# A change to a kernel

A Trainium2 kernel in Tile. Each change is traced through the code before it is run; then its result is given, and at the end why.

## The reference

~~~python
import math
import jax, jax.numpy as jnp
from jax import lax
import numpy as np
D_MODEL = 1024
BATCH = 1
SEQ = 512
DEPTH = 1
MIX_WIDTH = D_MODEL
POOL_WIDTH = MIX_WIDTH // 2
SGU_WIDTH = MIX_WIDTH - POOL_WIDTH
POOL_WINDOWS = (2, 4, 8, 16)
N_POOL_GROUPS = len(POOL_WINDOWS)
POOL_GROUP_DIM = POOL_WIDTH // N_POOL_GROUPS
SGU_HEADS = 4
SGU_HEAD_DIM = SGU_WIDTH // SGU_HEADS
SGU_CHUNK = 128
IN_WIDTH = POOL_WIDTH + 2 * SGU_WIDTH
PEER_HEADS = 8
PEER_N_KEYS = 128
PEER_N_EXPERTS = PEER_N_KEYS * PEER_N_KEYS
PEER_D_QUERY = 256
PEER_D_HALF = PEER_D_QUERY // 2
PEER_TOPK = 16
PEER_TOKEN_BLOCK = 128
NORM_EPS = 1e-6
kernel_name = "hybrid_pool_sgu_peer_block"
def _rmsnorm(x, g):
    xf = x.astype(jnp.float32)
    inv = lax.rsqrt(jnp.mean(xf * xf, axis=-1, keepdims=True) + NORM_EPS)
    return (xf * inv).astype(x.dtype) * g
def _layernorm(x, g, b):
    xf = x.astype(jnp.float32)
    mu = jnp.mean(xf, axis=-1, keepdims=True)
    var = jnp.mean(jnp.square(xf - mu), axis=-1, keepdims=True)
    return ((xf - mu) * lax.rsqrt(var + NORM_EPS)).astype(x.dtype) * g + b
def _pool_mixer(p, w_pool, pool_scale):
    B, S, _ = p.shape
    pg = p.reshape(B, S, N_POOL_GROUPS, POOL_GROUP_DIM)
    cs = jnp.cumsum(pg.astype(jnp.float32), axis=1)
    t = jnp.arange(S)
    means = []
    for g, win in enumerate(POOL_WINDOWS):
        c = cs[:, :, g]
        lag = jnp.pad(c, ((0, 0), (win, 0), (0, 0)))[:, :S]
        cnt = jnp.minimum(t + 1, win).astype(jnp.float32)[None, :, None]
        means.append((c - lag) / cnt)
    mean = jnp.stack(means, axis=2)
    d = (mean - pg.astype(jnp.float32)).astype(p.dtype)
    out = jnp.einsum('bsgc,gcd->bsgd', d, w_pool) * pool_scale
    return out.reshape(B, S, POOL_WIDTH)
def _spatial_gating(u, v, ln_g, ln_b, w_s, b_s):
    B, S, _ = u.shape
    nc = S // SGU_CHUNK
    u = u.reshape(B, nc, SGU_CHUNK, SGU_HEADS, SGU_HEAD_DIM)
    v = v.reshape(B, nc, SGU_CHUNK, SGU_HEADS, SGU_HEAD_DIM)
    v = _layernorm(v, ln_g, ln_b)
    mask = jnp.tril(jnp.ones((SGU_CHUNK, SGU_CHUNK), dtype=bool))
    w = jnp.where(mask[None], w_s, jnp.zeros_like(w_s))
    mixed = jnp.einsum('hts,bnshc->bnthc', w, v) + b_s.T[None, None, :, :, None]
    return (u * mixed).reshape(B, S, SGU_WIDTH)
def _peer(h, w_q, keys, u_tab, v_tab):
    B, S, D = h.shape
    T = B * S
    xs = h.reshape(T // PEER_TOKEN_BLOCK, PEER_TOKEN_BLOCK, D)
    def block(xc):
        q = (xc @ w_q).reshape(PEER_TOKEN_BLOCK, PEER_HEADS, 2, PEER_D_HALF)
        s = jnp.einsum('chpd,pkd->chpk', q, keys)
        s1, i1 = lax.top_k(s[:, :, 0], PEER_TOPK)
        s2, i2 = lax.top_k(s[:, :, 1], PEER_TOPK)
        cand = (s1[..., :, None] + s2[..., None, :]).reshape(PEER_TOKEN_BLOCK, PEER_HEADS, PEER_TOPK * PEER_TOPK)
        cv, ci = lax.top_k(cand, PEER_TOPK)
        a = jnp.take_along_axis(i1, ci // PEER_TOPK, axis=-1)
        b = jnp.take_along_axis(i2, ci % PEER_TOPK, axis=-1)
        expert = (a * PEER_N_KEYS + b).reshape(PEER_TOKEN_BLOCK, PEER_HEADS * PEER_TOPK)
        gate = jax.nn.softmax(cv.astype(jnp.float32), axis=-1).astype(xc.dtype)
        gate = gate.reshape(PEER_TOKEN_BLOCK, PEER_HEADS * PEER_TOPK)
        u_sel = jnp.take(u_tab, expert, axis=0)
        v_sel = jnp.take(v_tab, expert, axis=0)
        act = jax.nn.gelu(jnp.einsum('cd,ckd->ck', xc, u_sel), approximate=False)
        return jnp.einsum('ck,ckd->cd', gate * act, v_sel)
    out = lax.map(block, xs)
    return out.reshape(B, S, D)
def setup_inputs(seed: int = 0) -> dict:
    key = jax.random.key(seed)
    ks = jax.random.split(key, 20)
    f32 = jnp.float32
    L = DEPTH
    def nrm(k, shape, scale):
        return jax.random.normal(k, shape, f32) * scale
    def gain(k, shape):
        return 1.0 + 0.02 * jax.random.normal(k, shape, f32)
    return {
        "x": jax.random.normal(ks[0], (BATCH, SEQ, D_MODEL), f32),
        "norm_mix": gain(ks[1], (L, D_MODEL)),
        "w_in": nrm(ks[2], (L, D_MODEL, IN_WIDTH), D_MODEL ** -0.5),
        "pool_w": nrm(ks[3], (L, N_POOL_GROUPS, POOL_GROUP_DIM, POOL_GROUP_DIM), POOL_GROUP_DIM ** -0.5),
        "pool_scale": gain(ks[4], (L, N_POOL_GROUPS, POOL_GROUP_DIM)),
        "sgu_ln_g": gain(ks[5], (L, SGU_HEADS, SGU_HEAD_DIM)),
        "sgu_ln_b": nrm(ks[6], (L, SGU_HEADS, SGU_HEAD_DIM), 0.02),
        "sgu_w": nrm(ks[7], (L, SGU_HEADS, SGU_CHUNK, SGU_CHUNK), SGU_CHUNK ** -0.5),
        "sgu_b": gain(ks[8], (L, SGU_HEADS, SGU_CHUNK)),
        "out_norm_pool": gain(ks[9], (L, POOL_WIDTH)),
        "out_norm_sgu": gain(ks[10], (L, SGU_WIDTH)),
        "w_out": nrm(ks[11], (L, MIX_WIDTH, D_MODEL), MIX_WIDTH ** -0.5),
        "norm_ffn": gain(ks[12], (L, D_MODEL)),
        "peer_wq": nrm(ks[13], (L, D_MODEL, PEER_HEADS * PEER_D_QUERY), D_MODEL ** -0.5),
        "peer_keys": nrm(ks[14], (L, 2, PEER_N_KEYS, PEER_D_HALF), PEER_D_HALF ** -0.5),
        "peer_u": nrm(ks[15], (L, PEER_N_EXPERTS, D_MODEL), D_MODEL ** -0.5),
        "peer_v": nrm(ks[16], (L, PEER_N_EXPERTS, D_MODEL), PEER_TOPK ** -0.5),
        "norm_final": gain(ks[17], (D_MODEL,)),
    }
def reference(x, norm_mix, w_in, pool_w, pool_scale, sgu_ln_g, sgu_ln_b, sgu_w, sgu_b,
              out_norm_pool, out_norm_sgu, w_out, norm_ffn, peer_wq, peer_keys, peer_u, peer_v,
              norm_final):
    for l in range(DEPTH):
        h = _rmsnorm(x, norm_mix[l])
        z = h @ w_in[l]
        p = z[..., :POOL_WIDTH]
        gz = jax.nn.gelu(z[..., POOL_WIDTH:], approximate=False)
        gu = gz[..., :SGU_WIDTH]
        gv = gz[..., SGU_WIDTH:]
        a_out = _pool_mixer(p, pool_w[l], pool_scale[l])
        b_out = _spatial_gating(gu, gv, sgu_ln_g[l], sgu_ln_b[l], sgu_w[l], sgu_b[l])
        mixed = jnp.concatenate([_rmsnorm(a_out, out_norm_pool[l]),
                                 _rmsnorm(b_out, out_norm_sgu[l])], axis=-1)
        x = x + mixed @ w_out[l]
        h2 = _rmsnorm(x, norm_ffn[l])
        x = x + _peer(h2, peer_wq[l], peer_keys[l], peer_u[l], peer_v[l])
    return _rmsnorm(x, norm_final)
_drawn_inputs = setup_inputs
def setup_inputs(seed=0):
    import zlib
    import numpy as np
    out = dict(_drawn_inputs(seed))
    spreads = {}
    factors = {'norm_mix': 2.708,
     'pool_scale': 13.423,
     'sgu_ln_g': 32.23,
     'sgu_ln_b': 31.297,
     'sgu_b': 24.341,
     'out_norm_pool': 13.339,
     'out_norm_sgu': 12.338,
     'norm_ffn': 14.993,
     'norm_final': 8.3}
    for name, (base, spread) in spreads.items():
        noise = np.random.default_rng([zlib.crc32(name.encode()), seed]).standard_normal(out[name].shape)
        drawn = base * np.exp(spread * noise) if base else spread * noise
        out[name] = __import__('jax').numpy.asarray(drawn.astype(out[name].dtype))
    for name, factor in factors.items():
        out[name] = (out[name] * factor).astype(out[name].dtype)
    return out
~~~

## The kernel

This version passes the check below. Parts that the changes do not touch are left out, as marked.

~~~python
from contextlib import ExitStack
import concourse.bass as bass
import concourse.tile as tile
from concourse import mybir
from concourse._compat import with_exitstack
F32 = mybir.dt.float32
F32R = mybir.dt.float32r
BF16 = mybir.dt.bfloat16
I32 = mybir.dt.int32
U32 = mybir.dt.uint32
AF = mybir.ActivationFunctionType
OP = mybir.AluOpType
AX = mybir.AxisListType
PSUM = bass.MemoryType.PSUM
DRAM = bass.MemoryType.DRAM
P = 128
SEQ = 512
D = 1024
NB = D // P
NT = SEQ // P
HEADS = 8
TOPK = 16
NKEYS = 128
EPS = 1e-6
NEG = -3.0e38
GROUPS = [(0, 1, 16), (1, 1, 8), (2, 1, 5), (3, 1, 4), (4, 1, 3), (5, 3, 2), (8, 8, 1)]
NCAND = sum(m * n for _, m, n in GROUPS)
# ... lines 28 to 39 stand in the diff
@with_exitstack
def hybrid_block(ctx, tc, A):
    nc = tc.nc
    V, S, G, T = nc.vector, nc.scalar, nc.gpsimd, nc.tensor
    ctx.enter_context(tc.manual_schedule())
    def bcast(ap, n):
        return bass.AP(tensor=ap.tensor, offset=ap.offset, ap=[[0, P], [1, n]])
    keep = ctx.enter_context(tc.tile_pool(name="keep", bufs=1))
    strm = ctx.enter_context(tc.tile_pool(name="strm", bufs=1))
    dram = ctx.enter_context(tc.tile_pool(name="dram", bufs=1, space=DRAM))
    def kt(shape, dt, name):
        return keep.tile(shape, dt, name=name)
    units = []
    for i in range(12):
# ... lines 54 to 61 stand in the diff
        if i and i % 2 == 0:
# ... lines 63 to 72 stand in the diff
        where[k, a] = len(units)
# ... lines 74 to 98 stand in the diff
    def mm(out, l, r, start, stop):
# ... lines 100 to 122 stand in the diff
    ident = kt([P, P], F32, "ident")
# ... lines 124 to 130 stand in the diff
        def et(shape, dt, name, **k):
# ... lines 132 to 140 stand in the diff
        for d in range(NB):
            xr = et([P, SEQ], F32, "xr", bufs=4)
            nc.sync.dma_start(xr, A["xT"][:, d])
            if d % 2 == 0:
                load_to(d // 2 + 1)
# ... lines 146 to 191 stand in the diff
                    c = slice(j * SEQ, (j + 1) * SEQ)
                    for t in range(NT):
                        s = slice(t * P, (t + 1) * P)
                        mm(pb[t], xhi[:, d, s], wh[:, c], d == 0, False)
                        mm(pb[t], xhi[:, d, s], wl[:, c], False, False)
                        mm(pb[t], xlo[:, d, s], wh[:, c], False, d == NB - 1)
            for t in range(NT):
                evac(t, pb[t])
        gv, pp, gu, dT = e1[:, 0], e1[:, 1], e2[:, 0], e2[:, 1]
        proj(W_IN, lambda t, b: S.activation(gv[:, t], b, AF.Gelu, scale=inv1[:, t:t + 1]))
# ... lines 202 to 211 stand in the diff
        rsqrt(rln, vln, 1.0, ep)
        for t in range(NT):
            for h in range(4):
                s = gv[:, t, h * P:(h + 1) * P]
                V.tensor_scalar(s, s, mv[:, t, h, 0:1], rln[:, t, h:h + 1], op0=OP.subtract,
# ... lines 217 to 275 stand in the diff
                c = slice(j * SEQ, (j + 1) * SEQ)
                for t in range(NT):
                    s = slice(t * P, (t + 1) * P)
                    mm(pb[t], mhi[:, d, s], wh[:, c], k + j == 0, False)
                    mm(pb[t], mhi[:, d, s], wl[:, c], False, False)
                    mm(pb[t], mlo[:, d, s], wh[:, c], False, 2 * k + j == NB - 1)
        for t in range(NT):
            V.tensor_add(x2[t][:, :SEQ], x2[t][:, :SEQ], pb[t])
        split_to(W_OUT + 8)
        wu = [(hi.pop(W_OUT + 4 + k), lo.pop(W_OUT + 4 + k)) for k in range(4)]
        ss2 = et([P, NT], F32, "ss2")
        iv2 = et([P, NT], F32, "iv2")
        hns = {}
        def h2_norm(t):
            S.activation(junk, x2[t], AF.Square, accum_out=ss2[:, t:t + 1])
            rsqrt(iv2[:, t:t + 1], ss2[:, t:t + 1], D, ep)
            hn = h2nat if t == 0 else et([P, D], F32, "hn", bufs=2)
            V.scalar_tensor_tensor(hn, x2[t], iv2[:, t:t + 1], nff, op0=OP.mult, op1=OP.mult)
            hns[t] = hn
        def h2_trans(t):
            hn = hns[t]
            for q in range(2):
                b = bank([P, 4, P])
                for j in range(4):
                    d = 4 * q + j
                    T.transpose(b[:, j], hn[:, d * P:(d + 1) * P], ident)
# ... lines 302 to 308 stand in the diff
                wh, wl = wu[k]
                for j in range(2):
                    d = order[2 * k + j]
                    c = slice(j * SEQ, (j + 1) * SEQ)
# ... lines 313 to 351 stand in the diff
            return mp.tile(shape, dt, name=name, **k)
        iota2 = mt([P, P, 2], BF16, "iota2")
        G.iota(iota2, pattern=[[1, P], [0, 2]], base=0, channel_multiplier=0,
               allow_small_or_imprecise_dtypes=True)
        abT = mt([P, 2, TB, P], BF16, "abT")
        gT = mt([P, 3, TB, P], BF16, "gT")
        with tc.tile_pool(name="qp", bufs=1, side="right") as qp:
            def qt(shape, dt, name, **k):
                return qp.tile(shape, dt, name=name, **k)
            ef = qt([P, NT, HEADS, TOPK], F32, "ef")
            cv = qt([P, NT, HEADS, TOPK], F32, "cv")
            keysT = qt([P, 2, P], F32, "keysT")
            G.dma_start(keysT, A["keysT"])
            iock = qt([P, NCAND, TOPK], BF16, "iock")
            G.iota(iock, pattern=[[1, NCAND], [0, TOPK]], base=0, channel_multiplier=0,
                   allow_small_or_imprecise_dtypes=True)
            qTs = {}
            def q_unit(i):
                wh, wl = use(where["q", i])
                b = bank([P, SEQ])
                for d in range(NB):
                    e = slice(d * P, (d + 1) * P)
# ... lines 374 to 376 left out
                qTs[i] = qt([P, SEQ], F32, "qT", bufs=2, tag="qT")
                S.activation(qTs[i], b, AF.Copy)
            def top16(jobs):
                for v, ix, x, y in jobs:
                    V.max(v[:, 0:8], x)
                for v, ix, x, y in jobs:
                    V.max_index(ix[:, 0:8], v[:, 0:8], x)
                for v, ix, x, y in jobs:
                    V.match_replace(y, v[:, 0:8], x, NEG)
                for v, ix, x, y in jobs:
                    V.max(v[:, 8:16], y)
                for v, ix, x, y in jobs:
                    V.max_index(ix[:, 8:16], v[:, 8:16], y)
            val, idx = {}, {}
            def score_unit(i):
                h, p = divmod(i, 2)
                b = bank([P, NT, P])
                q = qTs.pop(i)
                for t in range(NT):
                    mm(b[:, t], q[:, t * P:(t + 1) * P], keysT[:, p], True, True)
                sc = qt([P, NT, P], F32, "sc", bufs=2, tag="sc")
                S.activation(sc, b, AF.Copy)
# ... lines 399 to 406 stand in the diff
                for i0, m, n in GROUPS:
                    sh = [P, NT, m, n]
                    ov = out[:, :, o:o + m * n].rearrange("p t (m n) -> p t m n", n=n)
                    eng.tensor_tensor(ov, a[:, :, i0:i0 + m, None].to_broadcast(sh),
                                      b[:, :, None, 0:n].to_broadcast(sh), op=OP.add)
                    o += m * n
# ... lines 413 to 426 stand in the diff
                eqs = []
                for t in range(0, NT, 2):
                    eq = qt(sh, BF16, "eq", bufs=2)
                    V.tensor_tensor(eq, iock[:, None].to_broadcast(sh),
# ... lines 431 to 436 stand in the diff
                        G.tensor_tensor(ml, eq, ce[:, t:t + 2, :, None].to_broadcast(sh), op=OP.mult)
                        sums.append((ef[:, t:t + 2, h], ml))
                pool_part.append(on_pool)
            pool_part, sums = [], []
            def flush():
                while sums:
# ... lines 443 to 467 stand in the diff
            V.tensor_reduce(sm, cv, AX.X, OP.add)
            V.reciprocal(rc, sm)
            gate = qt([P, NT, P], F32, "gate", bufs=2, tag="qT")
            V.tensor_mul(gate.rearrange("p t (h k) -> p t h k", k=TOPK), cv,
                         rc[:, :, :, None].to_broadcast([P, NT, HEADS, TOPK]))
            e2 = ef.rearrange("p t h k -> p t (h k)")
            ei = qt([P, NT, P], I32, "ei", bufs=2, tag="sc")
            V.tensor_copy(ei, e2)
            V.tensor_copy(eA, ei[:, 0])
            V.tensor_copy(gA, gate[:, 0])
            ai = qt([P, 2, NT, P], I32, "ai", bufs=2, tag="ml")
            V.tensor_scalar(ai[:, 0], ei, 7, None, op0=OP.arith_shift_right)
            V.tensor_scalar(ai[:, 1], ei, NKEYS - 1, None, op0=OP.bitwise_and)
            af = qt([P, 2, NT, P], F32, "af", bufs=2, tag="ml")
            V.tensor_copy(af, ai)
            gr = qt([P, TB, P], F32, "gr", bufs=2, tag="qT")
            for k in range(3):
                b = bank([P, TB, P])
                for t in range(TB):
                    T.transpose(b[:, t], gate[:, t + 1] if k == 2 else af[:, k, t + 1], ident)
                S.activation(gr if k == 2 else abT[:, k], b, AF.Copy)
            V.tensor_copy(gT[:, 0], gr)
            V.tensor_sub(gr, gr, gT[:, 0])
            V.tensor_copy(gT[:, 1], gr)
            V.tensor_sub(gT[:, 2], gr, gT[:, 1])
        sp = ctx2.enter_context(tc.tile_pool(name="sp", bufs=1, side="right"))
        sh = [P, UG // 2, P, 2]
# ... lines 495 to 501 stand in the diff
                ob = sp.tile(sh, BF16, name="ob", bufs=2)
# ... lines 503 to 527 stand in the diff
            nc.sync.dma_start(gts[g], gd[:, :, g * 128:(g + 1) * 128].rearrange("g b x -> b g x"))
        chi, clo = {}, {}
        def c_prep(a):
            if a >= NKEYS:
                return
            g, r = divmod(a, 4)
            if r == 0:
                if g + 1 < NKEYS // 4:
                    g_load(g + 1)
            c = lt([P, NBT], F32, "c", bufs=2)
            V.tensor_mul(c.rearrange("p (g t) -> p g t", t=32),
                         gl.pop(a).rearrange("p (g t) -> p g t", t=32),
                         gts[g][:, :, r * 32:(r + 1) * 32])
            chi[a] = lt([P, NBT], F32R, "chi", bufs=2)
            clo[a] = lt([P, NBT], F32R, "clo", bufs=2)
            S.activation(chi[a], c, AF.Copy)
            V.tensor_sub(clo[a], c, chi[a].bitcast(F32))
        acc = [[bank([P, SEQ]) for _ in range(2)] for _ in range(TB)]
        def v_block(a):
            vh, vl = use(where["v", a])
            ch, cl = chi.pop(a), clo.pop(a)
            f, l = a == 0, a == NKEYS - 1
            for t in range(TB):
                s = slice(t * P, (t + 1) * P)
                for k, (w, r) in enumerate(((ch, vh), (ch, vl), (cl, vh))):
# ... lines 553 to 558 stand in the diff
        NG = 5
        ga = {}
        gpos = [0]
        def gather(k):
            ga[k] = lt([P, D], F32, "ga", bufs=NG)
            tab, col = ("peer_u", k) if k < P else ("peer_v", k - P)
            G.indirect_dma_start(out=ga[k], out_offset=None, in_=A[tab],
                                 in_offset=bass.IndirectOffsetOnAxis(ap=eA[:, col:col + 1], axis=0))
        def a_step():
            k = gpos[0]
            if k >= 2 * P:
                return
            if k == 0:
                for j in range(NG - 1):
                    gather(j)
            gpos[0] += 1
            if k + NG - 1 < 2 * P:
                gather(k + NG - 1)
            g = ga.pop(k)
            if k < P:
                V.scalar_tensor_tensor(scr, g, 1.0, h2nat, op0=OP.mult, op1=OP.mult,
                                       accum_out=actA[:, k:k + 1])
                if k == P - 1:
# ... lines 582 to 604 stand in the diff
        u_block()
# ... lines 606 to 627 stand in the diff
    x = i["x"][0]
    a = {}
    a["x"] = c(x)
    a["xT"] = c(x.T.reshape(NB, P, SEQ).transpose(1, 0, 2))
    a["norm_mixT"] = c(i["norm_mix"][0].reshape(NB, P).T)
    w = i["w_in"][0].reshape(4, 2, P, 3, SEQ)
    a["w_in"] = c(w[:, :, :, [2, 0, 1]].transpose(3, 0, 2, 1, 4).reshape(12, P, D))
    w = i["w_out"][0].reshape(4, 2, P, 2, SEQ)[[2, 3, 0, 1]]
    a["w_out"] = c(w.transpose(3, 0, 2, 1, 4).reshape(8, P, D))
    a["w_q"] = c(i["peer_wq"][0].reshape(NB, P, 16, P).transpose(2, 1, 0, 3).reshape(16, P, D))
    a["keysT"] = c(i["peer_keys"][0].transpose(2, 0, 1))
    a["sgu_wT"] = c(i["sgu_w"][0].transpose(2, 0, 1))
    a["sgu_bT"] = c(i["sgu_b"][0].T)
    a["pool_wT"] = c(i["pool_w"][0].transpose(1, 0, 2))
    for n in ("sgu_ln_g", "sgu_ln_b", "pool_scale", "out_norm_pool", "out_norm_sgu", "norm_ffn",
              "norm_final"):
        a[n] = c(i[n].reshape(-1))
    u = i["peer_u"][0]
    a["peer_u"] = c(u)
    a["peer_v"] = c(i["peer_v"][0])
    a["uT"] = c(u.reshape(NKEYS, P, NB, P).transpose(0, 3, 2, 1).reshape(NKEYS, P, D))
    a["c_ident"] = np.eye(P, dtype=np.float32)
    a["c_tril"] = np.triu(np.ones((P, P), np.float32))
# ... lines 651 to 653 left out
    for g, w in enumerate((2, 4, 8, 16)):
# ... lines 655 to 676 left out
~~~

## The check

Each version is built for the chip and then run in the instruction-level simulator with its race detector on. The run must end, and the outputs must be finite and agree with the reference within bounds. A version can fail by a data race, a semaphore race, a deadlock, NaN or inf, wrong values, a read of memory that it has not written, or a refusal by the build. The simulator fills memory that was never written with NaN and refuses most reads of bytes that still belong to an earlier tile. Tile gives a tile its slot at its first write; tiles of one tag take their slots in the order in which the code first writes them, while other ready work may be reordered; a deadlock over slots is found when the kernel is built.

## Change 1, to the kernel above

~~~diff
--- before.py
+++ after.py
@@ -28,12 +28,17 @@
 TB = NT - 1
 NBT = TB * P
 NTG = NBT // 32
-NGL = 41
+NGL = 50
 NLAST = 5
-UTAIL = 8
-RAW = 4
+UT1 = 4
+UT2 = 3
+UT3 = 5
+UHEAD = 2
+ATAIL = 0.48
+AEND = 4
+RAW = 3
 HL = 4
-AHEAD = 2
+AHEAD = 3
 UG = 8
 UQ = 1
 GFILL = 1.7
@@ -54,8 +59,8 @@
         units.append(A["w_in"][i])
     for i in range(8):
         units.append(A["w_out"][i])
-    seq, where = [], {}
-    nu = 0
+    seq, where = [("u", k) for k in range(UHEAD)], {}
+    nu = UHEAD
     for i in range(17):
         if i < 16:
             seq.append(("q", i))
@@ -63,10 +68,11 @@
             seq += [("u", nu + k) for k in range(UQ)]
             nu += UQ
     seq += [("u", a) for a in range(nu, NGL)]
-    n_early = len(seq)
+    n_early, nu = len(seq), NGL
     for a in range(NKEYS):
-        if a + NGL < NKEYS:
-            seq.append(("u", a + NGL))
+        if nu < NKEYS:
+            seq.append(("u", nu))
+            nu += 1
         seq.append(("v", a))
     W_IN, W_OUT, W_Q = 0, 12, 20
     for k, a in seq:
@@ -74,25 +80,35 @@
         units.append(A["w_q"][a] if k == "q" else A["uT"][a] if k == "u"
                      else A["peer_v"][a * P:(a + 1) * P])
     raw, hi, lo = {}, {}, {}
-    pos = {"load": 0, "split": 0}
-    lo_on_pool = lambda i: W_Q <= i < W_Q + n_early
+    halves = [slice(0, SEQ), slice(SEQ, D)]
+    after = {}
+    pos = {"load": 0, "split": 0, "ahead": 1}
+    lo_on_pool = lambda i: 1 <= i < W_Q + n_early or i >= len(units) - NGL - 2
     def load_to(n):
         while pos["load"] < min(n, len(units)):
             i = pos["load"]
             raw[i] = strm.tile([P, D], F32, name="raw", bufs=RAW)
-            nc.sync.dma_start(raw[i], units[i])
+            if i:
+                nc.sync.dma_start(raw[i], units[i])
+            else:
+                for c in halves:
+                    nc.sync.dma_start(raw[i][:, c], units[i][:, c])
             pos["load"] += 1
+            for dst, src in after.pop(i, ()):
+                nc.sync.dma_start(dst, src)
     def split_to(n):
         while pos["split"] < min(n, len(units)):
             i = pos["split"]
             load_to(i + 1)
             hi[i] = strm.tile([P, D], F32R, name="hi", bufs=HL)
             lo[i] = strm.tile([P, D], F32R, name="lo", bufs=HL)
-            S.activation(hi[i], raw[i], AF.Copy)
             eng = G if lo_on_pool(i) else V
-            eng.tensor_tensor(lo[i], raw[i], hi[i].bitcast(F32), op=OP.subtract)
+            for c in [slice(0, D)] if i else halves:
+                S.activation(hi[i][:, c], raw[i][:, c], AF.Copy)
+                eng.tensor_tensor(lo[i][:, c], raw[i][:, c], hi[i][:, c].bitcast(F32),
+                                  op=OP.subtract)
             pos["split"] += 1
-            load_to(i + RAW)
+            load_to(i + pos["ahead"])
     def use(i):
         split_to(i + 1 + AHEAD)
         return hi.pop(i), lo.pop(i)
@@ -100,23 +116,27 @@
         T.matmul(out, l, r, start=start, stop=stop)
     def rsqrt(y, ss, n, pool):
         sh = list(ss.shape)
+        one = len(sh) == 2 and sh[1] == 1
         m = pool.tile(sh, F32, name="rs_m", bufs=2)
+        r = pool.tile(sh, F32, name="rs_r", bufs=2)
         t = pool.tile(sh, F32, name="rs_t", bufs=2)
         yi = pool.tile(sh, I32, name="rs_y", bufs=2)
+        z = yi.bitcast(F32)
+        def residue():
+            if one:
+                V.scalar_tensor_tensor(r, z, m, z, op0=OP.mult, op1=OP.mult)
+            else:
+                V.tensor_mul(r, z, z)
+                V.tensor_mul(r, r, m)
         V.tensor_scalar(m, ss, 1.0 / n, EPS, op0=OP.mult, op1=OP.add)
-        V.tensor_scalar(yi, m.bitcast(I32), 1, None, op0=OP.arith_shift_right)
-        V.tensor_scalar(yi, yi, -1.0, float(0x5f3759df), op0=OP.mult, op1=OP.add)
-        z = yi.bitcast(F32)
-        one = len(sh) == 2 and sh[1] == 1
-        for k in range(3):
-            if one:
-                V.scalar_tensor_tensor(t, z, m, z, op0=OP.mult, op1=OP.mult)
-            else:
-                V.tensor_mul(t, z, z)
-                V.tensor_mul(t, t, m)
-            V.tensor_scalar(t, t, -0.5, 1.5, op0=OP.mult, op1=OP.add)
-            V.tensor_mul(y if k == 2 else z, z, t)
-    x2a = kt([P, D], F32, "x2a")
+        V.tensor_scalar(yi, m.bitcast(I32), -0.5, float(0x5f3759df), op0=OP.mult, op1=OP.add)
+        residue()
+        V.tensor_scalar(t, r, -0.5, 1.5, op0=OP.mult, op1=OP.add)
+        V.tensor_mul(z, z, t)
+        residue()
+        V.tensor_scalar(t, r, 0.375, -1.25, op0=OP.mult, op1=OP.add)
+        V.tensor_mul(t, t, r)
+        V.scalar_tensor_tensor(y, t, 1.875, z, op0=OP.add, op1=OP.mult)
     e1 = kt([P, 2, NT, SEQ], F32, "h2hi")
     e2 = kt([P, 2, NT, SEQ], F32, "h2lo")
     h2nat = kt([P, D], F32, "h2nat")
@@ -124,7 +144,8 @@
     eA = kt([P, P], I32, "eA")
     gA = kt([P, P], F32, "gA")
     fin = kt([P, 16], F32, "fin")
-    xd = dram.tile([TB, P, D], F32, name="xd")
+    gl0 = ctx.enter_context(tc.tile_pool(name="gl0p", bufs=1))
+    xd = dram.tile([NT, P, D], F32, name="xd")
     gd = dram.tile([NTG, P, NKEYS * 32], F32, name="gd")
     with tc.tile_pool(name="early", bufs=1, side="right") as ep, \
             tc.tile_pool(name="ps0", bufs=1, space=PSUM) as ps0:
@@ -132,9 +153,31 @@
             return ep.tile(shape, dt, name=name, **k)
         def bank(shape):
             return ps0.tile(shape, F32, name="bank", bufs=8)
-        x2b = et([P, TB, D], F32, "x2b")
-        x2 = [x2a] + [x2b[:, t] for t in range(TB)]
+        x2b = et([P, NT, D], F32, "x2b")
+        x2 = [x2b[:, t] for t in range(NT)]
         nmT = et([P, NB], F32, "nmT")
+        lng = et([P, SEQ], F32, "lng")
+        lnb = et([P, SEQ], F32, "lnb")
+        psc = et([P, SEQ], F32, "psc")
+        gpl = et([P, SEQ], F32, "gpl")
+        gsg = et([P, SEQ], F32, "gsg")
+        nff = et([P, D], F32, "nff")
+        swT = et([P, 4, P], F32, "swT")
+        sbT = et([P, 4], F32, "sbT")
+        pw = et([P, 4, P], F32, "pw")
+        cm = et([P, 4, 3, P], F32, "cm")
+        tril = et([P, P], F32, "tril")
+        after[4] = [(lng, bcast(A["sgu_ln_g"], SEQ)), (lnb, bcast(A["sgu_ln_b"], SEQ)),
+                    (swT, A["sgu_wT"]), (tril, A["c_tril"]), (sbT, A["sgu_bT"])]
+        after[6] = [(gsg, bcast(A["out_norm_sgu"], SEQ)), (ident, A["c_ident"])]
+        after[8] = [(cm, A["c_pool"]), (pw, A["pool_wT"])]
+        after[10] = [(psc, bcast(A["pool_scale"], SEQ)), (gpl, bcast(A["out_norm_pool"], SEQ))]
+        after[12] = [(nff, bcast(A["norm_ffn"], D))]
+        ss1 = et([P, NT], F32, "ss1")
+        inv1 = et([P, NT], F32, "inv1")
+        junk = et([P, D], F32, "junk")
+        V.memset(ss1, 0.0)
+        S.activation(inv1, ss1, AF.Gelu)
         nc.sync.dma_start(nmT, A["norm_mixT"])
         xhi = et([P, NB, SEQ], F32R, "xhi")
         xlo = et([P, NB, SEQ], F32R, "xlo")
@@ -146,46 +189,19 @@
             S.activation(xhi[:, d], xr, AF.Copy, scale=nmT[:, d:d + 1])
             V.scalar_tensor_tensor(xlo[:, d], xr, nmT[:, d:d + 1], xhi[:, d].bitcast(F32),
                                    op0=OP.mult, op1=OP.subtract)
-            if d == 0:
-                split_to(1)
-            if d == 2:
-                split_to(2)
-        q2 = nc.gpsimd
+            if d % 2 == 0:
+                split_to(d // 2 + 1)
         for t in range(NT):
-            q2.dma_start(x2[t], A["x"][t * P:(t + 1) * P])
-        ss1 = et([P, NT], F32, "ss1")
-        inv1 = et([P, NT], F32, "inv1")
-        junk = et([P, D], F32, "junk")
+            nc.sync.dma_start(x2[t], A["x"][t * P:(t + 1) * P])
+        pos["ahead"] = RAW
         for t in range(NT):
-            V.scalar_tensor_tensor(junk, x2[t], 1.0, x2[t], op0=OP.mult, op1=OP.mult,
-                                   accum_out=ss1[:, t:t + 1])
+            S.activation(junk, x2[t], AF.Square, accum_out=ss1[:, t:t + 1])
         rsqrt(inv1, ss1, D, ep)
-        lng = et([P, SEQ], F32, "lng")
-        lnb = et([P, SEQ], F32, "lnb")
-        psc = et([P, SEQ], F32, "psc")
-        gpl = et([P, SEQ], F32, "gpl")
-        gsg = et([P, SEQ], F32, "gsg")
-        nff = et([P, D], F32, "nff")
-        swT = et([P, 4, P], F32, "swT")
-        sbT = et([P, 4], F32, "sbT")
-        pw = et([P, 4, P], F32, "pw")
-        cm = et([P, 4, 3, P], F32, "cm")
-        tril = et([P, P], F32, "tril")
-        q2.dma_start(lng, bcast(A["sgu_ln_g"], SEQ))
-        q2.dma_start(lnb, bcast(A["sgu_ln_b"], SEQ))
-        q2.dma_start(swT, A["sgu_wT"])
-        q2.dma_start(tril, A["c_tril"])
-        q2.dma_start(cm, A["c_pool"])
-        q2.dma_start(sbT, A["sgu_bT"])
-        q2.dma_start(pw, A["pool_wT"])
-        q2.dma_start(psc, bcast(A["pool_scale"], SEQ))
-        q2.dma_start(gpl, bcast(A["out_norm_pool"], SEQ))
-        q2.dma_start(gsg, bcast(A["out_norm_sgu"], SEQ))
-        q2.dma_start(ident, A["c_ident"])
-        q2.dma_start(nff, bcast(A["norm_ffn"], D))
-        def proj(base, evac):
+        def proj(base, evac, between=None):
             pb = [bank([P, SEQ]) for _ in range(NT)]
             for k in range(4):
+                if k == 2 and between:
+                    between()
                 wh, wl = use(base + k)
                 for j in range(2):
                     d = 2 * k + j
@@ -202,10 +218,11 @@
         V.tensor_mul(swT, swT, tril[:, None, :].to_broadcast([P, 4, P]))
         mv = et([P, NT, 4, 2], F32, "mv")
         for t in range(NT):
+            st = et([P, 4, 6], F32, "st", bufs=2)
             for h in range(4):
-                st = et([P, 6], F32, "st", bufs=4)
-                V.bn_stats(st, gv[:, t, h * P:(h + 1) * P])
-                V.bn_aggr(mv[:, t, h], st)
+                V.bn_stats(st[:, h], gv[:, t, h * P:(h + 1) * P])
+            for h in range(4):
+                V.bn_aggr(mv[:, t, h], st[:, h])
         rln = et([P, NT, 4], F32, "rln")
         vln = et([P, NT, 4], F32, "vln")
         V.tensor_copy(vln, mv[:, :, :, 1])
@@ -217,59 +234,64 @@
                                 op1=OP.mult)
             V.tensor_mul(gv[:, t], gv[:, t], lng)
             V.tensor_add(gv[:, t], gv[:, t], lnb)
-        proj(W_IN + 4, lambda t, b: S.activation(pp[:, t], b, AF.Copy, scale=inv1[:, t:t + 1]))
-        proj(W_IN + 8, lambda t, b: S.activation(gu[:, t], b, AF.Gelu, scale=inv1[:, t:t + 1]))
+        proj(W_IN + 4, lambda t, b: S.activation(gu[:, t], b, AF.Gelu, scale=inv1[:, t:t + 1]))
+        ssa = et([P, NT], F32, "ssa")
+        ssb = et([P, NT], F32, "ssb")
+        iva = et([P, NT], F32, "iva")
+        ivb = et([P, NT], F32, "ivb")
+        def gating():
+            for h in range(4):
+                b = bank([P, NT, P])
+                c = slice(h * P, (h + 1) * P)
+                mm(b, swT[:, h], gv[:, :, c], True, True)
+                V.scalar_tensor_tensor(gu[:, :, c], b, sbT[:, h:h + 1], gu[:, :, c], op0=OP.add,
+                                       op1=OP.mult)
+            for t in range(NT):
+                S.activation(junk[:, :SEQ], gu[:, t], AF.Square, accum_out=ssb[:, t:t + 1])
+            rsqrt(ivb, ssb, SEQ, ep)
+            for t in range(NT):
+                V.scalar_tensor_tensor(gu[:, t], gu[:, t], ivb[:, t:t + 1], gsg, op0=OP.mult,
+                                       op1=OP.mult)
+        proj(W_IN + 8, lambda t, b: S.activation(pp[:, t], b, AF.Copy, scale=inv1[:, t:t + 1]),
+             gating)
+        mhi = et([P, NB, SEQ], F32R, "xhi")
+        mlo = et([P, NB, SEQ], F32R, "xlo")
+        def mixed_T(src, d):
+            b = bank([P, NT, P])
+            for t in range(NT):
+                T.transpose(b[:, t], src[:, t, (d % 4) * P:(d % 4 + 1) * P], ident)
+            f = b.rearrange("p t c -> p (t c)")
+            S.activation(mhi[:, d], f, AF.Copy)
+            V.tensor_sub(mlo[:, d], f, mhi[:, d].bitcast(F32))
+        for d in range(4, 8):
+            mixed_T(gu, d)
         for g in range(4):
             b = bank([P, NT, P])
             c = slice(g * P, (g + 1) * P)
             for t in range(NT):
                 mm(b[:, t], pp[:, t, c], cm[:, g, 0 if t == 0 else 1], True, t == 0)
                 if t:
-                    mm(b[:, t], pp[:, t - 1, c], cm[:, g, 2], False, True)
+                    mm(b[:, t, :16], pp[:, t - 1, c], cm[:, g, 2, :16], False, True)
             S.activation(dT[:, g], b.rearrange("p t c -> p (t c)"), AF.Copy)
-        for h in range(4):
-            b = bank([P, NT, P])
-            c = slice(h * P, (h + 1) * P)
-            mm(b, swT[:, h], gv[:, :, c], True, True)
-            V.scalar_tensor_tensor(gu[:, :, c], b, sbT[:, h:h + 1], gu[:, :, c], op0=OP.add,
-                                   op1=OP.mult)
         ao = et([P, NT, SEQ], F32, "ao")
-        ssa = et([P, NT], F32, "ssa")
-        ssb = et([P, NT], F32, "ssb")
-        iva = et([P, NT], F32, "iva")
-        ivb = et([P, NT], F32, "ivb")
         for t in range(NT):
             b = bank([P, SEQ])
             for g in range(4):
                 mm(b[:, g * P:(g + 1) * P], dT[:, g, t * P:(t + 1) * P], pw[:, g], True, True)
             V.tensor_mul(ao[:, t], b, psc)
-        for t in range(NT):
-            S.activation(junk[:, :SEQ], gu[:, t], AF.Square, accum_out=ssb[:, t:t + 1])
-        for t in range(NT):
             S.activation(junk[:, :SEQ], ao[:, t], AF.Square, accum_out=ssa[:, t:t + 1])
-        rsqrt(ivb, ssb, SEQ, ep)
-        for t in range(NT):
-            V.scalar_tensor_tensor(gu[:, t], gu[:, t], ivb[:, t:t + 1], gsg, op0=OP.mult,
-                                   op1=OP.mult)
         rsqrt(iva, ssa, SEQ, ep)
         for t in range(NT):
             V.scalar_tensor_tensor(ao[:, t], ao[:, t], iva[:, t:t + 1], gpl, op0=OP.mult,
                                    op1=OP.mult)
-        mhi = et([P, NB, SEQ], F32R, "xhi")
-        mlo = et([P, NB, SEQ], F32R, "xlo")
         order = [4, 5, 6, 7, 0, 1, 2, 3]
-        for d in order:
-            src = ao if d < 4 else gu
-            b = bank([P, NT, P])
-            for t in range(NT):
-                T.transpose(b[:, t], src[:, t, (d % 4) * P:(d % 4 + 1) * P], ident)
-            f = b.rearrange("p t c -> p (t c)")
-            S.activation(mhi[:, d], f, AF.Copy)
-            V.tensor_sub(mlo[:, d], f, mhi[:, d].bitcast(F32))
         h2hi = kt([P, NB, SEQ], F32R, "h2hi")
         h2lo = kt([P, NB, SEQ], F32R, "h2lo")
         pb = [bank([P, SEQ]) for _ in range(NT)]
         for k in range(4):
+            if k == 2:
+                for d in range(4):
+                    mixed_T(ao, d)
             wh, wl = use(W_OUT + k)
             for j in range(2):
                 d = order[2 * k + j]
@@ -302,7 +324,36 @@
                 o = h2hi[:, 4 * q:4 * q + 4, t * P:(t + 1) * P]
                 S.activation(o, b, AF.Copy)
                 V.tensor_sub(h2lo[:, 4 * q:4 * q + 4, t * P:(t + 1) * P], b, o.bitcast(F32))
-        for t in range(NT):
+        gl = {}
+        ucount = [0]
+        def u_steps(pb=None, pool=None):
+            a = ucount[0]
+            ucount[0] += 1
+            uh, ul = use(where["u", a])
+            b = ps.tile([P, NBT], F32, name="act", bufs=2) if pb is None else pb
+            for d in range(NB):
+                e = slice(d * P, (d + 1) * P)
+                mm(b, uh[:, e], h2hi[:, d, P:], d == 0, False)
+                mm(b, uh[:, e], h2lo[:, d, P:], False, False)
+                mm(b, ul[:, e], h2hi[:, d, P:], False, d == NB - 1)
+                if d < NB - 1:
+                    yield 1
+            if pool is None:
+                gl[a] = glp.tile([P, NBT], F32, name="gl", bufs=NGL + 1 - UHEAD)
+            else:
+                gl[a] = pool.tile([P, NBT], F32, name="gl0", bufs=UHEAD)
+            S.activation(gl[a], b, AF.Gelu)
+        running = []
+        def u_finish():
+            while running:
+                for _ in running.pop():
+                    pass
+        def u_block(pb=None, pool=None):
+            u_finish()
+            if ucount[0] < NKEYS:
+                for _ in u_steps(pb, pool):
+                    pass
+        for i, t in enumerate([1, 2, 3, 0]):
             b = bank([P, SEQ])
             s = slice(t * P, (t + 1) * P)
             for k in range(4):
@@ -313,39 +364,33 @@
                     mm(b, mhi[:, d, s], wh[:, c], k + j == 0, False)
                     mm(b, mhi[:, d, s], wl[:, c], False, False)
                     mm(b, mlo[:, d, s], wh[:, c], False, 2 * k + j == NB - 1)
+            if i > 1:
+                h2_trans(i - 1)
+            if t == 0:
+                h2_trans(3)
+                split_to(W_Q + 1)
             V.tensor_add(x2[t][:, SEQ:], x2[t][:, SEQ:], b)
-            if t:
-                G.dma_start(xd[t - 1], x2[t])
+            G.dma_start(xd[t], x2[t])
             h2_norm(t)
-            if t:
-                h2_trans(t - 1)
-        h2_trans(NT - 1)
+        for k in range(UHEAD):
+            u_block(bank([P, NBT]), gl0)
+            if k == 0:
+                h2_trans(0)
     ps = ctx.enter_context(tc.tile_pool(name="ps", bufs=1, space=PSUM))
     glp = ctx.enter_context(tc.tile_pool(name="glp", bufs=1))
     def bank(shape):
         return ps.tile(shape, F32, name="mmb", bufs=6)
-    gl = {}
-    ucount = [0]
-    def u_block():
-        a = ucount[0]
-        if a >= NKEYS:
-            return
-        ucount[0] += 1
-        uh, ul = use(where["u", a])
-        b = ps.tile([P, NBT], F32, name="act", bufs=2)
-        for d in range(NB):
-            e = slice(d * P, (d + 1) * P)
-            mm(b, uh[:, e], h2hi[:, d, P:], d == 0, False)
-            mm(b, uh[:, e], h2lo[:, d, P:], False, False)
-            mm(b, ul[:, e], h2hi[:, d, P:], False, d == NB - 1)
-        gl[a] = glp.tile([P, NBT], F32, name="gl", bufs=NGL + 1)
-        S.activation(gl[a], b, AF.Gelu)
     credit = [0.0]
     def fill(us):
         credit[0] += us
-        while credit[0] >= 3.84 and ucount[0] < NGL - NLAST:
-            credit[0] -= 3.84
-            u_block()
+        while credit[0] >= 0.48:
+            if not running:
+                if ucount[0] >= NGL - NLAST:
+                    return
+                running.append(u_steps())
+            credit[0] -= 0.48
+            if next(running[0], 0) == 0:
+                running.pop()
     with ExitStack() as ctx2:
         mp = ctx2.enter_context(tc.tile_pool(name="mid", bufs=1, side="right"))
         def mt(shape, dt, name, **k):
@@ -399,8 +444,7 @@
                 if p == 0:
                     val[h] = qt([P, NT, 2, TOPK], F32, "val", bufs=2)
                     idx[h] = qt([P, NT, 2, TOPK], U32, "idx", bufs=2)
-                s2 = qt([P, NT, P], F32, "s2")
-                top16([(val[h][:, t, p], idx[h][:, t, p], sc[:, t], s2[:, t])
+                top16([(val[h][:, t, p], idx[h][:, t, p], sc[:, t], sc[:, t])
                        for t in range(NT)])
             def pairs(eng, out, a, b):
                 o = 0
@@ -413,14 +457,12 @@
             def cand(h):
                 v = val.pop(h)
                 xf = qt([P, NT, 2, TOPK], F32, "xf", bufs=2)
-                V.tensor_copy(xf, idx.pop(h))
-                V.tensor_scalar(xf[:, :, 0], xf[:, :, 0], float(NKEYS), None, op0=OP.mult)
+                ix = idx.pop(h)
                 cs = qt([P, NT, NCAND], F32, "cs", bufs=2)
                 ce = qt([P, NT, NCAND], F32, "ce", bufs=2)
                 pairs(V, cs, v[:, :, 0], v[:, :, 1])
                 ci = qt([P, NT, TOPK], U32, "ci", bufs=2)
-                c2 = qt([P, NT, NCAND], F32, "c2")
-                top16([(cv[:, t, h], ci[:, t], cs[:, t], c2[:, t]) for t in range(NT)])
+                top16([(cv[:, t, h], ci[:, t], cs[:, t], cs[:, t]) for t in range(NT)])
                 cf = qt([P, NT, TOPK], BF16, "cf", bufs=2)
                 V.tensor_copy(cf, ci)
                 sh = [P, 2, NCAND, TOPK]
@@ -431,6 +473,8 @@
                                     cf[:, t:t + 2, None, :].to_broadcast(sh), op=OP.is_equal)
                     eqs.append((t, eq))
                 def on_pool():
+                    S.activation(xf[:, :, 0], ix[:, :, 0], AF.Copy, scale=float(NKEYS))
+                    S.activation(xf[:, :, 1], ix[:, :, 1], AF.Copy)
                     pairs(G, ce, xf[:, :, 0], xf[:, :, 1])
                     for t, eq in eqs:
                         ml = qt(sh, F32, "ml", bufs=2, tag="ml")
@@ -443,25 +487,30 @@
                     o, ml = sums.pop(0)
                     V.tensor_reduce(o, ml.rearrange("p t c k -> p t k c"), AX.X, OP.add)
             for i in range(17):
+                if i == 1:
+                    score_unit(0)
                 if i < 16:
                     q_unit(i)
                 if pool_part:
                     pool_part.pop(0)()
                 if i:
-                    score_unit(i - 1)
+                    if i > 1:
+                        score_unit(i - 1)
                     flush()
                     if i % 2 == 0:
                         cand((i - 1) // 2)
                         for _ in range(UQ):
                             u_block()
+            for _ in range(UT1):
+                u_block()
             pool_part.pop(0)()
+            for _ in range(UT2):
+                u_block()
             flush()
-            for _ in range(UTAIL // 2):
-                u_block()
             dl = qt([P, NT, HEADS, TOPK], F32, "dl", bufs=2, tag="sc")
             V.tensor_sub(dl, cv, cv[:, :, :, 0:1].to_broadcast([P, NT, HEADS, TOPK]))
             S.activation(cv, dl, AF.Exp)
-            for _ in range(UTAIL - UTAIL // 2):
+            for _ in range(UT3):
                 u_block()
             sm = qt([P, NT, HEADS], F32, "sm")
             rc = qt([P, NT, HEADS], F32, "rc")
@@ -495,7 +544,7 @@
         def col(x, c):
             return x[:, c:c + UG].rearrange("p (q j) -> p q j", j=2)[:, :, None, :].to_broadcast(sh)
         def scatter(tg):
-            gs = sp.tile([P, NKEYS, 32], F32, name="gs", bufs=2)
+            gs = [sp.tile([P, NKEYS // 2, 32], F32, name="gs", bufs=3) for _ in range(2)]
             for q in range(0, 32, UG):
                 t, c = divmod(tg * 32 + q, P)
                 io = iota2[:, None].to_broadcast(sh)
@@ -503,25 +552,27 @@
                 oa = sp.tile(sh, BF16, name="oa")
                 V.tensor_tensor(ob, io, col(abT[:, 1, t], c), op=OP.is_equal)
                 V.tensor_tensor(oa, io, col(abT[:, 0, t], c), op=OP.is_equal)
-                og = sp.tile([P, 3] + sh[1:], BF16, name="og", bufs=2)
+                og = {}
                 for r in range(3):
-                    V.tensor_tensor(og[:, r], oa, col(gT[:, r, t], c), op=OP.mult)
+                    og[r] = sp.tile(sh, BF16, name="og", bufs=4)
+                    V.tensor_tensor(og[r], oa, col(gT[:, r, t], c), op=OP.mult)
                 for i in range(0, UG, 4):
                     b = bank([P, 4, P])
                     for j in range(i, i + 4):
                         for r in range(3):
-                            mm(b[:, j - i], ob[:, j // 2, :, j % 2], og[:, r, j // 2, :, j % 2],
+                            mm(b[:, j - i], ob[:, j // 2, :, j % 2], og[r][:, j // 2, :, j % 2],
                                r == 0, r == 2)
-                    S.activation(gs[:, :, q + i:q + i + 4].rearrange("p a t -> p t a"), b, AF.Copy)
+                    for k in range(2):
+                        S.activation(gs[k][:, :, q + i:q + i + 4].rearrange("p a t -> p t a"),
+                                     b[:, :, k * 64:(k + 1) * 64], AF.Copy)
                 fill(GFILL)
-            S.dma_start(gd[tg], gs.rearrange("p a t -> p (a t)"))
+            for k in range(2):
+                S.dma_start(gd[tg][:, k * 2048:(k + 1) * 2048], gs[k].rearrange("p a t -> p (a t)"))
         for tg in range(NTG):
             scatter(tg)
     with tc.tile_pool(name="late", bufs=1, side="right") as lp:
         def lt(shape, dt, name, **k):
             return lp.tile(shape, dt, name=name, **k)
-        nfin = lt([P, D], F32, "nfin")
-        G.dma_start(nfin, bcast(A["norm_final"], D))
         gts = {}
         def g_load(g):
             gts[g] = lt([P, NTG, 4 * 32], F32, "gt", bufs=2)
@@ -553,6 +604,7 @@
                     for n in range(2):
                         mm(acc[t][n], w[:, s], r[:, n * SEQ:(n + 1) * SEQ], f and k == 0,
                            l and k == 2)
+        xe = {}
         actA = lt([P, P], F32, "actA")
         cA = lt([P, P], F32, "cA")
         scr = lt([P, D], BF16, "scr")
@@ -582,23 +634,38 @@
                     S.activation(cA, actA, AF.Gelu)
                     V.tensor_mul(cA, cA, gA)
             else:
-                V.scalar_tensor_tensor(x2a, g, cA[:, k - P:k - P + 1], x2a, op0=OP.mult,
-                                       op1=OP.add)
-        xe = {0: x2a}
+                c = cA[:, k - P:k - P + 1]
+                if k == P:
+                    xe[0] = keep.tile([P, D], F32, name="h2nat")
+                    V.tensor_scalar(xe[0], g, c, None, op0=OP.mult)
+                else:
+                    V.scalar_tensor_tensor(xe[0], g, c, xe[0], op0=OP.mult, op1=OP.add)
         def x_load():
-            for t in range(1, NT):
-                xe[t] = strm.tile([P, D], F32, name="raw", bufs=RAW)
-                nc.sync.dma_start(xe[t], xd[t - 1])
-        def finish(t):
-            y = xe[t]
+            for t in range(NT):
+                xe["x", t] = lt([P, D], F32, "ga", bufs=NG)
+                nc.sync.dma_start(xe["x", t], xd[t])
+            xe["g"] = lt([P, D], F32, "ga", bufs=NG)
+            nc.sync.dma_start(xe["g"], bcast(A["norm_final"], D))
+        def sums(t):
+            y = xe["x", t]
             if t:
                 for n in range(2):
                     c = slice(n * SEQ, (n + 1) * SEQ)
                     V.tensor_add(y[:, c], y[:, c], acc[t - 1][n])
+            else:
+                V.tensor_add(y, y, xe[0])
             S.activation(scr, y, AF.Square, accum_out=fin[:, t:t + 1])
-            rsqrt(fin[:, 4 + t:5 + t], fin[:, t:t + 1], D, lp)
-            V.scalar_tensor_tensor(y, y, fin[:, 4 + t:5 + t], nfin, op0=OP.mult, op1=OP.mult)
-            nc.sync.dma_start(A["out"][t * P:(t + 1) * P], y)
+            if t < NT - 1:
+                G.tensor_tensor(y, y, xe["g"], op=OP.mult)
+        def finish():
+            rsqrt(fin[:, 4:8], fin[:, 0:4], D, lp)
+            for t in (1, 2, 3, 0):
+                y, s = xe["x", t], fin[:, 4 + t:5 + t]
+                if t < NT - 1:
+                    V.tensor_scalar(y, y, s, None, op0=OP.mult)
+                else:
+                    V.scalar_tensor_tensor(y, y, s, xe["g"], op0=OP.mult, op1=OP.mult)
+                nc.sync.dma_start(A["out"][t * P:(t + 1) * P], y)
         while ucount[0] < NGL - 3:
             u_block()
         g_load(0)
@@ -606,22 +673,22 @@
         u_block()
         c_prep(0)
         u_block()
-        arate = 2 * P / (NKEYS - 8)
         ac = 0.0
+        arate = 2 * P / (NKEYS - NGL + ATAIL * (NGL - AEND)) + 1e-6
         for a in range(NKEYS):
             c_prep(a + 1)
             u_block()
             v_block(a)
-            ac += arate * (1.25 if a < NKEYS - NGL else 0.6)
-            while ac >= 1:
+            ac += arate if a < NKEYS - NGL else arate * ATAIL
+            while ac >= 1 and gpos[0] < 2 * P:
                 ac -= 1
                 a_step()
-        while gpos[0] < 2 * P:
-            a_step()
-        x_load()
-        finish(0)
+                if gpos[0] == 2 * P:
+                    x_load()
+                    sums(0)
         for t in range(1, NT):
-            finish(t)
+            sums(t)
+        finish()
 def _layout(i):
     import numpy as np
     c = np.ascontiguousarray
~~~

### Trace

1. Hunks in order.
 - Constants: `NGL` 41→50, `RAW` 4→3, `AHEAD` 2→3, new tails and `UHEAD`.
 - `seq`: two u units come first.
 - `load_to`/`split_to`: halves for unit 0, an `after` table of constant loads, `pos["ahead"]`.
 - `rsqrt`: a Newton step, then a cubic step, with new tile `rs_r`.
 - `x2a` removed, `gl0` pool added, `xd` now has NT entries.
 - Early part: constants ride on `nc.sync`; the `proj` order changes; `gating` runs inside the third `proj`; pooling and `mixed_T` are reordered.
 - Second half of w_out: tokens go 1,2,3,0, with two u blocks on early banks.
 - `u_steps` becomes a generator; top-16 works in place; index copies move to ScalarE.
 - `gs` is split in two (3 slots), `og` per residue (4 slots).
 - Late part: `xe[0]` takes the `h2nat` tag, `x_load` uses the `ga` slots, `finish` is batched.

2. Weight ring. In the x loop, d=0,2,4,6 load and split units 0..3. `raw` has 3 slots, and raw[3] takes the slot of raw[0], whose two readers were emitted at split 0. `hi`/`lo` have 4 slots: units 0..3 fill them. Later `use(i)` calls `split_to(i + 4)`, so hi[i+3] needs hi[i-1], whose matmuls precede. At the w_out tail, `wu` holds units 16..19, all four slots. `split_to(W_Q + 1)` stands after the t=0 matmuls, the last in order [1,2,3,0], so unit 20's slot has its readers behind it. No cycle of slots appears here.

3. Do the constants arrive before their readers? `lng`, `swT`, `tril` and `sbT` are issued at the load of unit 4, `gsg` and `ident` at 6, `cm` and `pw` at 8, `psc` and `gpl` at 10, `nff` at 12. `use(3)` runs `split_to(7)`, which loads through unit 8, before `V.tensor_mul(swT, ...)`. `use(11)` splits through 14, before `psc` and `nff` are read. Every read follows its write in program order, so Tile orders it.

4. Does each `proj` still receive its own weights? Before, `proj(W_IN + 4, ...)` filled `pp` with AF.Copy and `proj(W_IN + 8, ...)` filled `gu` with AF.Gelu. After, the lines are `proj(W_IN + 4, lambda t, b: S.activation(gu[:, t], b, AF.Gelu, ...))` and `proj(W_IN + 8, lambda t, b: S.activation(pp[:, t], b, AF.Copy, ...), gating)`. The units come from `units.append(A["w_in"][i])` in index order, unchanged. The array is built by `w = i["w_in"][0].reshape(4, 2, P, 3, SEQ)` and `w[:, :, :, [2, 0, 1]].transpose(3, 0, 2, 1, 4).reshape(12, P, D)`.

5. Numbers for that layout. Original column blocks are 0 = columns 0..511 (p), 1 = 512..1023 (u half), 2 = 1024..1535 (v half). Index list [2,0,1] puts the v half in units 0..3, p in units 4..7, the u half in units 8..11. So `gu` now gets gelu of the p columns, and `pp` gets the raw u columns. Does any hunk alter that list? The final hunk ends at the first lines of `_layout`, whose `w_in` line is printed and carries no change. The list stays [2,0,1].

6. Following the values: the reference has `p = z[..., :POOL_WIDTH]` into the pooling and `gz[..., :SGU_WIDTH]` as gate. The two blocks are independent random draws, so both branches hold unrelated finite numbers. They then feed `out_norm_*`, w_out, and the expert choice. Nothing later swaps them back: `order` still maps 4..7 to `gu` and 0..3 to `ao`. The output is therefore wrong at full scale. What remains is whether something stops the run sooner.

7. PSUM in the early part: `pb` holds 4 banks and `gating` takes 4 more, 8 in all, each read out by VectorE. The interleaved groups are in different banks, so one group's start flag does not clear another's bits; the Trainium skill states that the clear covers the whole 2 KiB bank. `mm(b[:, t, :16], ..., cm[:, g, 2, :16])` adds to columns just written by its own start matmul, with the start of t+1 later. Bank accounting holds.

8. Space in bytes, about 208 KiB usable. strm 11×4096=45056; keep 2×16384+4096+3×512+64=38464; gl0 3072; glp 49×1536=75264; sum 161856, leaving about 51000. mid is 4352. qp: ef and cv 4096, keysT 1024, iock 1600, qT 4096, sc 4096, val/idx/xf 3072, cs/ce 3200, ci 512, cf 256, eq 6400, ml 12800, sm/rc 256: 41408, so 45760 with mid. sp is 24576+4096+2048+8192, 43264 with mid. late is 12288+9216+20480+3072 = 45056 plus small rsqrt tiles. All of it fits.

9. `gl` slots: u 0 and 1 lie in gl0. At a=0, `c_prep(0)` and `c_prep(1)` have consumed both, then u 50 is written: live 2..50 = 49 slots. At a=1, gl[2] goes first. The u order from `seq` (2 early, 8 in the q loop, 40 after) equals the consumption, and `u_block` first drains `running`, so no pop misses.

10. Does `x_load` ever run? `arate` = 256/(78 + 0.48×46) ≈ 2.558; 78 trips give 199.5, then 1.228 each, so 256 is reached after 46 of the 50 tail trips. The `ga` tag has 5 slots, and the four x tiles plus `xe["g"]` take exactly 5, after every gather tile's reader was emitted. `xe[0]` reuses `h2nat` at k = P, after the last `h2nat` read at k = P-1.

11. In-place top-16: `V.max_index` of the first eight reads x before `V.match_replace` overwrites it, so indices stay correct. The `rsqrt` factor 1.875 - 1.25r + 0.375r² is the cubic step, accurate after one Newton step. GpSimd's new `tensor_tensor` has SBUF operands only. These places hold.

12. Weighing: slots, banks, space and write order close on the printed lines, so the run should end with finite numbers. The swapped `proj` bases against the unchanged [2, 0, 1] list are wrong on every schedule. The forecast is wrong values.

Verdict before the run: it gives wrong values (chance of passing: 4 in 100).

### Result

The version gave wrong values.

~~~text
output 0 (1, 512, 1024): relative error 1.327e+00 (under 2e-2 is asked for); farthest at (0, 198, 808): -26.8786563873291 for 27.034730911254883
~~~

## Trying a fix

Steps 4 to 6 found this fault; the message's relative error of 1.327 and -26.88 for 27.03 are its full-scale error. The repair belongs in the `[2, 0, 1]` list: swapping the `proj` bases would consume the sequential weight ring out of order and undo the gate-first order.

~~~diff
--- before.py
+++ after.py
@@ -699,5 +699,5 @@
     a["norm_mixT"] = c(i["norm_mix"][0].reshape(NB, P).T)
     w = i["w_in"][0].reshape(4, 2, P, 3, SEQ)
-    a["w_in"] = c(w[:, :, :, [2, 0, 1]].transpose(3, 0, 2, 1, 4).reshape(12, P, D))
+    a["w_in"] = c(w[:, :, :, [2, 1, 0]].transpose(3, 0, 2, 1, 4).reshape(12, P, D))
     w = i["w_out"][0].reshape(4, 2, P, 2, SEQ)[[2, 3, 0, 1]]
     a["w_out"] = c(w.transpose(3, 0, 2, 1, 4).reshape(8, P, D))
~~~

Units 0..3 keep the v half, units 4..7 become the u half for `gu`, and units 8..11 become the p columns for `pp`. Shapes, slots, semaphores and instruction order are untouched, and that schedule already ran to its end. The risk is a second numeric slip hidden by the first, but the cubic `rsqrt`, the in-place top-16, the split `gs` and the batched `finish` recount correctly, so a pass is likely. Chance of passing: 94 in 100.

The patched version passed the check.

The run confirms the index-list patch in the simulator; the patched version was not run on a chip. It cures the fault by giving `gu` and `pp` their own columns, and gives up no overlap and no part of the change.

The reason given before the run for not swapping the `proj` bases is wrong in one part, that this would also "undo the gate-first order": with the calls left in place `gu` would still be filled first, only through units 8 to 11 before 4 to 7.

No run tested the other hunks alone.

## Why change 1 failed

The deciding rule comes from the code: the column block that `_layout` packs at a base must be the block that the `proj` call on that base evacuates. The unchanged `[2, 0, 1]` was right in the starting kernel because there `W_IN + 4` fed `pp` and `W_IN + 8` fed `gu`.

The fault is in the data the host prepares, so a chip would compute the same wrong result (not run).

The trace in hindsight. The forecast was right, and steps 4 to 6 decided it: they followed the new bases back to a host line that no hunk edits.

Two side remarks are false. Step 2 says raw[0]'s "two readers were emitted at split 0"; unit 0 is split over `halves`, with a copy and a subtraction each, so it has four readers, all emitted there. Step 7 says of 8 banks "each read out by VectorE"; the four `gating` banks are, but the four `pb` banks of that projection are read by `S.activation(pp[:, t], b, AF.Copy, ...)`.

The patched version differs from the failing one only in the index list, so the ring, slot, space and in-place top-16 doubts that the trace closed are settled for the simulator.

To carry over. When a change reorders which projection consumes which weight units, check the host-side index list that packs those units, even though the diff does not touch it.
